# A change to a kernel

A Trainium2 kernel in Tile for eight cores. Each change is traced through the code before it is run; then its result is given, and at the end why.

## The inputs

From the reference program:

~~~python
D_MODEL = 1024
BATCH = 1
SEQ = 256
DEPTH = 2
HEAD_DIM = 64
D_MIX = D_MODEL
NSA_HEADS = (D_MIX // 2) // HEAD_DIM
NSA_KV_HEADS = 2
NSA_GROUP = NSA_HEADS // NSA_KV_HEADS
CMP_LEN = 32
CMP_STRIDE = 16
CMP_HIDDEN = 256
SLC_BLOCK = 64
SLC_TOPK = 16
WINDOW = 512
WIN_BLOCK = 128
SEL_QBLOCK = 64
N_BRANCH = 3
CONV_CH = D_MIX // 4
CONV_K = 31
RET_HEADS = (D_MIX // 4) // HEAD_DIM
RET_CHUNK = 128
ROPE_BASE = 10000.0
D_FF = ((8 * D_MODEL // 3 + 255) // 256) * 256
N_EXPERTS = 8
TOP_K = 2
MOE_BLOCK = 256
NSA_Q_W = NSA_HEADS * HEAD_DIM
NSA_KV_W = NSA_KV_HEADS * HEAD_DIM
NSA_GATE_W = NSA_HEADS * N_BRANCH
RET_W = RET_HEADS * HEAD_DIM
IN_SPLITS = (NSA_Q_W, NSA_KV_W, NSA_KV_W, NSA_KV_W, NSA_KV_W, NSA_KV_W, NSA_KV_W, NSA_GATE_W, 2 * CONV_CH, RET_W, RET_W, RET_W, RET_W)
D_IN = NSA_Q_W + 6 * NSA_KV_W + NSA_GATE_W + 2 * CONV_CH + 4 * RET_W
NEG_INF = -1e30
FORCE_SCORE = 1e9
EPS = 1e-6
kernel_name = 'hybrid_nsa_conformer_retention_moe'
def setup_float32(seed: int = 0) -> dict:
    key = jax.random.key(0)
    ks = jax.random.split(key, 20)
    L = DEPTH
    ND = (DEPTH + 1) // 2
    NM = DEPTH // 2
    nrm = lambda k, shape, s: jax.random.normal(k, shape, jnp.float32) * s
    return {
        'x': nrm(ks[0], (BATCH, SEQ, D_MODEL), 1.0),
        'ln_attn': 1.0 + nrm(ks[1], (L, D_MODEL), 0.1),
        'w_in': nrm(ks[2], (L, D_MODEL, D_IN), D_MODEL ** -0.5),
        'cmp_pe': nrm(ks[3], (L, 2, CMP_LEN, HEAD_DIM), 0.1),
        'cmp_w1': nrm(ks[4], (L, 2, CMP_LEN * HEAD_DIM, CMP_HIDDEN), (CMP_LEN * HEAD_DIM) ** -0.5),
        'cmp_w2': nrm(ks[5], (L, 2, CMP_HIDDEN, HEAD_DIM), CMP_HIDDEN ** -0.5),
        'conv_w': nrm(ks[6], (L, CONV_K, CONV_CH), CONV_K ** -0.5),
        'conv_b': nrm(ks[7], (L, CONV_CH), 0.02),
        'conv_ln_g': 1.0 + nrm(ks[8], (L, CONV_CH), 0.1),
        'conv_ln_b': nrm(ks[9], (L, CONV_CH), 0.02),
        'conv_pw': nrm(ks[10], (L, CONV_CH, CONV_CH), CONV_CH ** -0.5),
        'ret_gn': 1.0 + nrm(ks[11], (L, RET_W), 0.1),
        'w_out': nrm(ks[12], (L, D_MIX, D_MODEL), D_MIX ** -0.5),
        'ln_ffn': 1.0 + nrm(ks[13], (L, D_MODEL), 0.1),
        'ffn_w13': nrm(ks[14], (ND, D_MODEL, 2 * D_FF), D_MODEL ** -0.5),
        'ffn_w2': nrm(ks[15], (ND, D_FF, D_MODEL), D_FF ** -0.5),
        'router': nrm(ks[16], (NM, D_MODEL, N_EXPERTS), D_MODEL ** -0.5),
        'moe_w13': nrm(ks[17], (NM, N_EXPERTS, D_MODEL, 2 * D_FF), D_MODEL ** -0.5),
        'moe_w2': nrm(ks[18], (NM, N_EXPERTS, D_FF, D_MODEL), D_FF ** -0.5),
        'ln_final': 1.0 + nrm(ks[19], (D_MODEL,), 0.1),
    }
def setup_float32(seed=0):
    import zlib
    import numpy as np
    out = dict(_drawn_inputs(seed))
    spreads = {}
    factors = {'conv_ln_b': 3.084}
    for name, (base, spread) in spreads.items():
        noise = np.random.default_rng([zlib.crc32(name.encode()), seed]).standard_normal(out[name].shape)
        drawn = base * np.exp(spread * noise) if base else spread * noise
        out[name] = __import__('jax').numpy.asarray(drawn.astype(out[name].dtype))
    for name, factor in factors.items():
        out[name] = (out[name] * factor).astype(out[name].dtype)
    return out
def setup_inputs():
    return {k: jnp.asarray(v).astype(jnp.bfloat16) for k, v in setup_float32(0).items()}
~~~

## The kernel

This version passes the check below. Parts that the changes do not touch are left out, as marked.

~~~python
import numpy as np
import ml_dtypes
import concourse.bass as bass
from concourse import mybir
BF = mybir.dt.bfloat16
F32 = mybir.dt.float32
F16 = mybir.dt.float16
U32 = mybir.dt.uint32
I32 = mybir.dt.int32
A = mybir.AluOpType
AF = mybir.ActivationFunctionType
X = mybir.AxisListType.X
G8 = [list(range(8))]
ALL8 = ("core_a", "core_b", "hbm")
N1 = 96
N2 = 80
def input_shard_spec():
    return {
        "moe_w13": (None, ALL8, None, None),
        "moe_w2": (None, ALL8, None, None),
        "ffn_w2": (None, ALL8, None),
    }
def _tables():
# ... lines 24 to 41 left out
    rope = np.concatenate([np.tile(co, (4, 1)), np.concatenate([si, -si, si, -si], axis=0)], axis=1).astype(np.float16)
# ... lines 43 to 53 left out
def kernel(tc, ins, outs):
# ... lines 55 to 67 left out
    with tc.sbuf_pool(name="const", bufs=1) as cpool, \
# ... lines 69 to 73 left out
        def psum(shape, name):
            return pp.tile(shape, F32, name=name, tag="ps")
        dma = nc.sync.dma_start
        dma2 = nc.gpsimd.dma_start
        mm = nc.tensor.matmul
        V = nc.vector
        S = nc.scalar
        def act(out, in_, func, **kw):
            return nc.scalar.activation(out=out, in_=in_, func=func, **kw)
        nc.scalar.preload_act_table_set("natural_log_exp_and_others")
        ones_b = cpool.tile([128, 128], BF, name="ones_b")
        V.memset(ones_b[:], 1.0)
        ones_f = cpool.tile([128, 128], F32, name="ones_f")
        V.memset(ones_f[:], 1.0)
        ones_m = cpool.tile([128, 128], BF, name="ones_m")
        V.memset(ones_m[:], 1.0 / 256)
        epsn = cpool.tile([128, 2], F32, name="epsn")
        V.memset(epsn[:, 0:1], 1e-6)
        V.memset(epsn[:, 1:2], 1e-5)
        wz = cpool.tile([128, 512], F16, name="wz")
        V.memset(wz[:], 0.0)
        xf = opool.tile([128, 2, 1024], BF, name="xf", offset=33344)
        for a in range(2):
            dma(out=xf[:, a, :], in_=ins["x"][0, 128 * a:128 * a + 128, :])
        cb = cpool.tile([128, 833], BF, name="cb")
        dma(out=cb[:], in_=cb_d[:, :])
        xs = cpool.tile([32, 1024], BF, name="xs")
        dma(out=xs[:], in_=ins["x"][0, bass.ds(pid * 32, 32), :])
        rows = cpool.tile([104, 128], BF, name="rows")
        dma(out=rows[0:16, :], in_=ins["ln_attn"].rearrange("l (k p) -> (l k) p", p=128))
        dma(out=rows[40:104, :], in_=ins["cmp_pe"].rearrange("l v (j r) d -> (l v j) (r d)", r=2))
        dma2(out=rows[16:32, :], in_=ins["ln_ffn"].rearrange("l (k p) -> (l k) p", p=128))
        dma2(out=rows[32:40, :], in_=ins["ln_final"].rearrange("(k p) -> k p", p=128))
        crows = cpool.tile([8, 128], BF, name="crows")
# ... lines 108 to 113 left out
        ident_b = cb[:, 0:128]
        causal_b = cb[:, 128:256]
# ... lines 116 to 120 left out
        valid = cb[:, 832:833]
        gates = []
        cws = {}
        def after(inst):
            gates.append(inst)
        def bulk(out, in_):
            i = dma(out=out, in_=in_)
            if gates:
                tc.add_manual_dep(i.ins, gates[-1].ins.name,
                                  mybir.DependencyInfo(mybir.DependencyClass.Sync, mybir.DependencyReason.DATA),
                                  reason="keep bulk loads out of the exchanges' way")
            return i
        def load_win(l):
            w = opool.tile([128, 8, 739], BF, name=f"win{l}", offset=(17408, 61440)[l])
# ... lines 135 to 141 left out
            def more(n):
                for c0, m, d0 in todo[:n]:
                    bulk(out=w[:, :, d0:d0 + m], in_=s[:, :, bass.ds(c0, m)])
                del todo[:n]
                return w
            return more
        def load_cmp(l, part=(0, 1)):
            if l not in cws:
                cws[l] = (opool.tile([128, 2, 16, 64], BF, name=f"cw1_{l}", offset=(29248, 73280)[l]),
                          wpool.tile([64, 2, 64], BF, name=f"cw2_{l}"))
            w, w2 = cws[l]
            for v in part:
                bulk(out=w[:, v], in_=ins["cmp_w1"][l, v].rearrange("(j p) h -> p j h", p=128)[:, :, bass.ds(sub * 64, 64)])
                bulk(out=w2[:, v], in_=ins["cmp_w2"][l, v, bass.ds(sub * 64, 64), :])
            return w, w2
        def load_post(l):
            wo = opool.tile([96, 8, 1024], BF, name=f"wo{l}", offset=(45056, 17408)[l])
            wob = opool.tile([128, 2, 1024], BF, name=f"wob{l}", offset=(38016, 33792)[l])
            bulk(out=wob[:], in_=ins["w_out"][l, 512:768, :].rearrange("(m p) n -> p m n", p=128))
            bulk(out=wo[0:64], in_=ins["w_out"][l, 0:512, :].rearrange("(r p) n -> p r n", p=64))
            bulk(out=wo[64:96], in_=ins["w_out"][l, 768:1024, :].rearrange("(r p) n -> p r n", p=32))
            return wo, wob
# ... lines 164 to 167 left out
        rope = cpool.tile([128, 2, 256], F16, name="rope")
        dma(out=rope[:].rearrange("p a t -> p (a t)"), in_=rp_d[:, :])
        pc = cpool.tile([128, 392], F16, name="pc")
        dma(out=pc[:], in_=pc_d[bass.ds(pid, 1), :, :].rearrange("a p n -> (a p) n"))
        onehot = pc[:, 384:392]
        cwr = cpool.tile([64, 32], BF, name="cwr")
        gnb = cpool.tile([128, 2, 32], BF, name="gnb")
# ... lines 175 to 178 left out
        pwn = cpool.tile([128, 2, 2, 256], BF, name="pwn")
        dma2(out=pwn[:], in_=ins["conv_pw"].rearrange("l (j p) n -> p l j n", p=128))
        rt = cpool.tile([128, 8, 8], BF, name="rt")
        dma2(out=rt[:], in_=ins["router"][0].rearrange("(k p) e -> p k e", p=128))
        def load_ffn():
            fw = opool.tile([128, 8 * 704 + 3 * 1024], BF, name="fw", offset=0)
            fw13 = fw[:, 0:5632].rearrange("p (k n) -> p k n", k=8)
            fw2 = fw[:, 5632:8704].rearrange("p (m n) -> p m n", m=3)
            s13 = ins["ffn_w13"][0].rearrange("(k p) n -> p k n", p=128)
            for b in range(2):
                bulk(out=fw13[:, :, 352 * b:352 * b + 352], in_=s13[:, :, bass.ds(2816 * b + pid * 352, 352)])
            return fw13, fw2
        def load_ffn2(fw2):
            bulk(out=fw2[:, 0:2, :], in_=ins["ffn_w2"][0, 0:256, :].rearrange("(m p) n -> p m n", p=128))
            bulk(out=fw2[0:96, 2, :], in_=ins["ffn_w2"][0, 256:352, :])
# ... lines 194 to 196 left out
        def load_ew13(n):
            for h in range(half[0], half[0] + n):
                j, b = h // 2, h % 2
                if b == 1:
                    bulk(out=ew13[j][:, 1], in_=e13[:, :, 2816 + 256 * j:2816 + 256 * j + 256])
                    continue
                if j < 7:
                    t = wpool.tile([128, 2, 8, 256], BF, name=f"ew13_{j}")
                else:
                    t = opool.tile([128, 2, 8, 256], BF, name=f"ew13_{j}", offset=45056 + 8192 * (j - 7))
                bulk(out=t[:, 0], in_=e13[:, :, 256 * j:256 * j + 256])
                ew13.append(t)
            half[0] += n
        e2 = ins["moe_w2"][0, 0].rearrange("(m p) n -> p m n", p=128)
        ew2 = []
        def load_ew2():
            for u in range(2):
                t = opool.tile([128, 22, 512], BF, name=f"ew2_{u}", offset=22528 * u)
                for m in range(0, 22, 4):
                    n = min(4, 22 - m)
                    bulk(out=t[:, m:m + n, :], in_=e2[:, m:m + n, 512 * u:512 * u + 512])
                ew2.append(t)
        ident = cpool.tile([128, 128], F16, name="ident")
        V.tensor_copy(ident[:], ident_b)
        xT = apool.tile([128, 8, 32], F32, name="xT0", tag="xA")
# ... lines 222 to 226 left out
        colT = cpool.tile([128, 104], F32, name="colT")
# ... lines 228 to 230 left out
        peT = cpool.tile([128, 64], BF, name="peT")
        V.tensor_copy(peT[:], colT[:, 40:104])
        pwr = cpool.tile([128, 2, 2, 256], BF, name="pwr")
        lt = {}
        def conv_consts():
            rt32 = cpool.tile([128, 8, 8], F32, name="rt32")
            nc.gpsimd.tensor_copy(rt32[:], rt[:])
            cwT = cpool.tile([128, 18], F32, name="cwT")
# ... lines 239 to 246 left out
            ccol = cpool.tile([128, 2, 8], F32, name="ccol")
# ... lines 248 to 252 left out
            for l in range(2):
                t = cpool.tile([128, 8, 32], BF, name=f"wd{l}")
# ... lines 255 to 258 left out
        def pw_consts():
            selm = cpool.tile([128, 2, 64], BF, name="selm")
            V.tensor_copy(selm[:].rearrange("p m (r q) -> p m r q", r=4), ident_b.rearrange("p (r m q) -> p m r q", m=2, q=16))
            for l in range(2):
                p = psum([128, 2, 256], "p_pwr")
                for m in range(2):
                    for j in range(2):
                        mm(p[64 * j:64 * j + 64, m, :], lhsT=selm[:, m, :], rhs=pwn[:, l, j, :], start=True, stop=True)
                S.copy(out=pwr[:, l], in_=p[:])
        def rstd_of(out, in_, scale, eps_col, tmp):
            act(tmp, in_, AF.Ln, scale=scale, bias=eps_col)
            act(out, tmp, AF.Exp, scale=-0.5)
        def sync_dep(later, earlier):
            tc.add_manual_dep(later.ins, earlier.ins.name,
                              mybir.DependencyInfo(mybir.DependencyClass.Sync, mybir.DependencyReason.DATA),
                              reason="placed behind it")
        def behind(later, earlier):
            tc.add_manual_dep(later.ins, earlier.ins.name,
                              mybir.DependencyInfo(mybir.DependencyClass.NoSync, mybir.DependencyReason.DATA),
                              reason="order on one engine")
        def warm(after_i, n):
            p = psum([128, 512], "p_warm")
            for _ in range(n):
                sync_dep(mm(p[:], lhsT=ident[:], rhs=wz[:], start=True, stop=True), after_i)
        def tables(name, after_i):
            sync_dep(nc.scalar.preload_act_table_set(name), after_i)
        hl = []
        def norm(xT, gcol, name, want32=False):
            sq = tpool.tile([128, 8, 32], BF, name="sq")
            act(sq[:], xT[:], AF.Square)
            xg = tpool.tile([128, 8, 32], F32, name="xg")
# ... lines 290 to 294 left out
            r = tpool.tile([128, 2, 32], F32, name="rstd")
            rstd_of(r[:, 1, :], p[:], 1.0 / 1024, epsn[:, 0:1], r[:, 0, :])
            rb = r[:, 1, :].unsqueeze(1).to_broadcast([128, 8, 32])
            h = apool.tile([128, 8, 32], F16, name=f"h_{name}", tag="h")
            if want32:
                h32 = apool.tile([128, 8, 32], F32, name=f"h32_{name}")
# ... lines 301 to 304 left out
            return h
        def gather(src, dst, pattern):
            with tc.collective(replica_groups=G8, shared_outs=[dst], sems=1) as cc:
                inc = cc.remote_dma_broadcast_einops(dst, src, remote_sem=cc.sems[0], repeat=pattern)
                cc.wait_inc(cc.sems[0], inc, acquire=[dst])
        def exchange(src, dst, pattern):
            with tc.collective(replica_groups=G8, shared_outs=[dst], sems=1) as cc:
                inc = cc.remote_dma_broadcast_einops(dst, src, remote_sem=cc.sems[0], rearrange=pattern)
                cc.wait_inc(cc.sems[0], inc, acquire=[dst])
        def alltoall(src, dst):
            with tc.collective(replica_groups=G8, shared_outs=[dst], sems=1) as cc:
                inc = cc.remote_dma_broadcast_einops(dst, src, remote_sem=cc.sems[0], rearrange="R p S f -> S p R f")
                cc.wait_inc(cc.sems[0], inc, acquire=[dst])
        def all_tokens(h, name):
            ha = apool.tile([128, 8, 256], F16, name="ha_" + name, tag="ha")
            gather(h[:].rearrange("p k t -> p (k t)"), ha[:], "R p f -> S p R f")
            return ha
        def kview(ha, k):
            return ha[:, :, 32 * k:32 * k + 32]
        def v3(ap):
            return ap.rearrange("p (r t) -> p r t", r=8)
        def cmp_bias(l, cw1):
            p = psum([64, 2], "p_pe")
            for v in range(2):
                for j in range(16):
                    mm(p[:, v:v + 1], lhsT=cw1[:, v, j, :],
                       rhs=peT[:, 32 * l + 16 * v + j:32 * l + 16 * v + j + 1], start=(j == 0), stop=(j == 15))
            b = cpool.tile([64, 2], F32, name=f"peb{l}")
            V.tensor_copy(b[:], p[:])
            return b
        def mixer(l, xT, hv, hk, win, cmpw, post, peb, w_cks, w_csr, w_of):
            cw1, cw2 = cmpw
            def proj(c0, out, m):
                for k in range(8):
                    o, h = hv(out, k)
                    i = mm(o, lhsT=win[:, k, c0:c0 + m], rhs=h, start=(k == 0), stop=(k == 7))
                return i
# ... lines 342 to 346 left out
            c2 = apool.tile([128, 2, 256], F16, name=f"c2{l}", tag="c2")
# ... lines 348 to 357 left out
            qT = apool.tile([64, 256], F16, name=f"qT{l}", tag="qT")
            ksT = apool.tile([64, 256], F16, name=f"ksT{l}", tag="ksT")
            kwT = apool.tile([64, 256], F16, name=f"kwT{l}", tag="kwT")
# ... lines 361 to 371 left out
            ch = tpool.tile([64, 2, 15], F32, name="ch")
            V.tensor_tensor(out=ch[:], in0=pch[:, :, 0:15], in1=peb[:].unsqueeze(2).to_broadcast([64, 2, 15]), op=A.add)
            ce = tpool.tile([64, 2, 15], F32, name="ce")
# ... lines 375 to 377 left out
            ch16 = tpool.tile([64, 2, 15], F16, name="ch16")
            V.tensor_tensor(out=ch16[:], in0=ch[:], in1=ce[:], op=A.mult)
            pck = psum([64, 80], "p_ck")
            mm(pck[:, 0:15], lhsT=cw2[:, 0, :], rhs=ch16[:, 0, :], start=True, stop=True)
            mm(pck[0:15, 16:80], lhsT=ch16[:, 1, :], rhs=cw2[:, 1, :], start=True, stop=True)
            cks = apool.tile([64, 80], F32, name=f"cks{l}", tag="cks")
            nc.gpsimd.memset(cks[:], 0.0)
            V.tensor_copy(cks[:, 0:15], pck[:, 0:15])
            cks_i = V.tensor_copy(cks[0:15, 16:80], pck[0:15, 16:80])
            ckr = apool.tile([64, 8, 80], F32, name=f"ckr{l}", tag="ckr")
            gather(cks[:], ckr[:], "R p f -> S p R f")
            w_cks(cks_i)
            pA = psum([128, 256], "p_A")
            pB = psum([128, 512], "p_B")
            for b, kT in ((0, ksT), (1, kwT)):
                mm(pA[:, 128 * b:128 * b + 128], lhsT=ident_b, rhs=causal_b, start=True, stop=False)
                mm(pA[:, 128 * b:128 * b + 128], lhsT=qT[:, 0:128], rhs=kT[:, 0:128], start=False, stop=True)
            for b, kT in ((0, ksT), (1, kwT)):
                mm(pB[:, 256 * b:256 * b + 256], lhsT=qT[:, 128:256], rhs=kT[:], start=True, stop=False)
                mm(pB[:, 256 * b + 128:256 * b + 256], lhsT=ident_b, rhs=causal_b, start=False, stop=True)
            mx = tpool.tile([128, 2, 3], F32, name="mx")
            nmx = tpool.tile([128, 2, 3], F32, name="nmx")
            pr = tpool.tile([128, 800], F16, name="pr")
            sm = tpool.tile([128, 2, 3], F32, name="sm")
            def exps(segs):
                for src, c0, n, a, b in segs:
                    act(pr[:, c0:c0 + n], src, AF.Exp, scale=0.125, bias=nmx[:, a, b:b + 1], accum_out=sm[:, a, b:b + 1])
# ... lines 405 to 413 left out
            eg3 = tpool.tile([128, 2, 3], F32, name="eg3")
# ... lines 415 to 417 left out
            ec = tpool.tile([32, 256], F32, name="ec")
# ... lines 419 to 421 left out
            hc = apool.tile([128, 288], F16, name=f"hc{l}", tag="hc")
            nc.gpsimd.memset(hc[:], 0.0)
            hg = tpool.tile([32, 256], F16, name="hg")
            V.tensor_tensor(out=hg[:], in0=p2[64:96, :], in1=ec[:], op=A.mult)
            for q in range(4):
                nc.gpsimd.tensor_copy(hc[32 * q:32 * q + 32, 30 - q:286 - q], hg[:])
            p3 = psum([128, 256], "p_3")
            proj(384, p3[:], 128)
            rr = tpool.tile([128, 2, 256], F16, name="rr")
# ... lines 431 to 435 left out
            rqk = apool.tile([64, 2, 256], F16, name=f"rqk{l}", tag="rqk")
            S.copy(out=rqk[:], in_=prr[:])
            wt = tpool.tile([128, 2, 3], F32, name="wt")
            V.reciprocal(out=wt[:, :, 1:3], in_=sm[:, :, 1:3])
            V.tensor_tensor(out=wt[:, :, 1:3], in0=wt[:, :, 1:3], in1=eg3[:, :, 1:3], op=A.mult)
            dg = tpool.tile([128, 2, 3, 128], F16, name="dg")
            def diag(a, b):
                V.tensor_scalar(out=dg[:, a, b, :], in0=ident[:], scalar1=wt[:, a, b:b + 1], scalar2=None, op0=A.mult)
# ... lines 444 to 447 left out
            for i in range(8):
                mm(pcv[:], lhsT=lt["wd"][l][:, i, :], rhs=hc[:, 4 * i:4 * i + 256], start=(i == 0), stop=(i == 7))
            cx = tpool.tile([32, 256], F16, name="cx")
            act(cx[:], pcv[:], AF.Identity, bias=lt["cwT"][0:32, 16 + l:17 + l])
            pc2 = psum([16, 2, 256], "p_c2")
            for m in range(2):
                mm(pc2[:, m, :], lhsT=ident[0:32, 16 * m:16 * m + 16], rhs=cx[:], start=True, stop=True)
            csr = apool.tile([16, 8, 2, 32], F16, name=f"csr{l}", tag="csr")
            csr_i = S.copy(out=csr[:].rearrange("q s m t -> q m s t"), in_=pc2[:].rearrange("q m (s t) -> q m s t", s=8))
            cvr = apool.tile([128, 64], F16, name=f"cvr{l}", tag="cvr")
            exchange(csr[:].rearrange("q s m t -> q s (m t)"), cvr[:], "R q S f -> S (R q) f")
            mine = ckr[:, bass.ds(grp_v * 4, 4), :]
            cka = tpool.tile([64, 2, 80], F32, name="cka")
            V.tensor_tensor(out=cka[:], in0=mine[:, 0:2, :], in1=mine[:, 2:4, :], op=A.add)
            kcT = tpool.tile([64, 15], F16, name="kcT")
            vc = tpool.tile([15, 64], F16, name="vc")
# ... lines 464 to 469 left out
            V.reduce_max(out=mx[:, :, 0], in_=pC[:, :, 0:15], axis=X)
            V.tensor_scalar(out=nmx[:, :, 0], in0=mx[:, :, 0], scalar1=-0.125, scalar2=None, op0=A.mult)
            exps([(pC[:, 0, 0:15], 768, 15, 0, 0), (pC[:, 1, 0:15], 784, 15, 1, 0)])
            p4 = psum([128, 2, 224], "p_4")
            for a in range(2):
                for k in range(8):
                    behind(mm(p4[:, a, :], lhsT=hk[:, k, 128 * a:128 * a + 128], rhs=win[:, k, 512:736], start=(k == 0), stop=(k == 7)), pc_i)
# ... lines 477 to 479 left out
            rpt = tpool.tile([128, 384], F16, name="rpt")
            V.tensor_tensor(out=rpt[:], in0=prs[:], in1=pc[:, 0:384], op=A.mult)
            vv = apool.tile([128, 2, 192], F16, name=f"vv{l}", tag="vv")
            S.copy(out=vv[:], in_=p4[:, :, 0:192])
            eg = tpool.tile([128, 2, 32], F32, name="eg")
# ... lines 485 to 487 left out
            sg = tpool.tile([128, 2, 32], F32, name="sg")
# ... lines 489 to 494 left out
            pt = apool.tile([128, 2, 384], F16, name=f"pt{l}", tag="pt")
# ... lines 496 to 513 left out
            cd = tpool.tile([128, 2, 32], F32, name="cd")
            V.tensor_tensor(out=cd[:], in0=cvr[:].rearrange("p (m t) -> p m t", m=2),
                            in1=pmu[:].unsqueeze(1).to_broadcast([128, 2, 32]), op=A.subtract)
            cq = tpool.tile([128, 2, 32], BF, name="cq")
# ... lines 518 to 526 left out
            ptc = tpool.tile([15, 256], F16, name="ptc")
            S.copy(out=ptc[:], in_=pTc[:])
            st = tpool.tile([128, 2, 6], F32, name="st")
            mv = tpool.tile([128, 2, 2], F32, name="mv")
# ... lines 531 to 533 left out
            rs = tpool.tile([128, 2, 2], F32, name="rs")
            rstd_of(rs[:, 1, :], mv[:, :, 1], 1.0, epsn[:, 1:2], rs[:, 0, :])
            ro = tpool.tile([128, 2, 32], F32, name="ro")
            ro16 = tpool.tile([128, 2, 32], F16, name="ro16")
# ... lines 538 to 541 left out
            of = apool.tile([96, 256], F16, name=f"of{l}", tag="of")
# ... lines 543 to 545 left out
            for a in range(2):
                mm(prt[:, 128 * a:128 * a + 128], lhsT=ro16[:, a, :], rhs=ident[:], start=True, stop=True)
            of2_i = V.tensor_copy(of[64:96, :], prt[:])
            fr = apool.tile([96, 8, 32], F16, name=f"fr{l}", tag="fr")
            exchange(of[:].rearrange("p (s t) -> p s t", s=8), fr[:], "R p S f -> S p R f")
            w_of(of2_i)
            if l == 0:
                pw_consts()
            warm(of_i, 8)
            ls = tpool.tile([128, 2, 32], F32, name="lns")
            rstd_of(ls[:, 1, :], pva[:], 1.0, epsn[:, 1:2], ls[:, 0, :])
            z = tpool.tile([128, 3, 2, 32], F32, name="z")
# ... lines 558 to 566 left out
            u16 = tpool.tile([128, 2, 32], F16, name="u16")
# ... lines 568 to 572 left out
            t16 = tpool.tile([128, 2, 32], F16, name="t16")
# ... lines 574 to 579 left out
            xc = apool.tile([128, 8, 32], F32, name=f"xc{l}", tag="xc")
# ... lines 581 to 585 left out
            xn = apool.tile([128, 8, 32], F32, name=f"xm{l}", tag="xB")
            V.tensor_tensor(out=xn[:], in0=xc[:], in1=py[:], op=A.add)
            return xn
        def reduce_back(xT, ysrc, name, tag="xA", last=None):
            yr = apool.tile([128, 8, 256], F16, name="yr_" + name, tag="hk")
            if last is not None:
                warm(last, 7)
            alltoall(ysrc[:], yr[:])
            p = psum([128, 256], "p_yr")
            for r in range(8):
                i = mm(p[:], lhsT=ident[:], rhs=yr[:, r, :], start=(r == 0), stop=(r == 7))
            xn = apool.tile([128, 8, 32], F32, name="xr_" + name, tag=tag)
            V.tensor_tensor(out=xn[:].rearrange("p k t -> p (k t)"), in0=xT[:].rearrange("p k t -> p (k t)"), in1=p[:], op=A.add)
            return xn
        def swiglu(pab, out, n):
            s = tpool.tile([128, 256], F32, name="sil", bufs=2)
            act(s[0:n, 0:pab.shape[2]], pab[:, 0, :], AF.Silu)
            return V.tensor_tensor(out=out, in0=s[0:n, 0:pab.shape[2]], in1=pab[:, 1, :], op=A.mult)
        warm(first, 3)
        ss = cpool.tile([128, 4], F32, name="ss")
        jk = apool.tile([128, 2, 1024], BF, name="jk", tag="ysrc")
        act(jk[:, 0, :], xf[:, 0, :], AF.Square, accum_out=ss[:, 0:1])
        V.scalar_tensor_tensor(out=jk[:, 1, :], in0=xf[:, 1, :], scalar=1.0, in1=xf[:, 1, :], op0=A.mult, op1=A.mult,
                               accum_out=ss[:, 1:2])
        rstd_of(ss[:, 2:4], ss[:, 0:2], 1.0 / 1024, epsn[:, 0:1], ss[:, 0:2])
        xr = apool.tile([128, 2, 1024], F16, name="xr", tag="ha")
        V.tensor_scalar(out=xr[:, 0, :], in0=xf[:, 0, :], scalar1=ss[:, 2:3], scalar2=None, op0=A.mult)
        act(xr[:, 1, :], xf[:, 1, :], AF.Copy, scale=ss[:, 3:4])
        hk = apool.tile([128, 8, 256], F16, name="hk_0", tag="hk")
# ... lines 615 to 626 left out
        ld = {}
        def hv1(out, k, a=None):
            if a is None:
                return v3(out), kview(ha, k)
            return out.rearrange("p (r t) -> p r t", r=4), ha[:, 4 * a:4 * a + 4, 32 * k:32 * k + 32]
        def load_some(n):
            def go(i):
                after(i)
                load_ew13(n)
            return go
        def cks0(i):
            after(i)
            ld["post"] = load_post(0)
            ld["win1"] = load_win(1)
            ld["win1"](2)
        def csr0(i):
            after(i)
            ld["fw"] = load_ffn()
            load_ffn2(ld["fw"][1])
        def of0(i):
            after(i)
            ld["cmp1"] = load_cmp(1)
            load_ew13(2)
        def hv0(out, k, a=None):
            return (out, hk[:, k, :]) if a is None else (out, hk[:, k, 128 * a:128 * a + 128])
        xT = mixer(0, xT, hv0, hk, win0, cmp0, lambda: ld["post"], None, cks0, csr0, of0)
# ... lines 653 to 658 left out
        fa = apool.tile([128, 3, 256], F16, name="fa")
        for i, n in ((0, 128), (1, 128), (2, 96)):
            p = psum([128, 2, 256], "p_f")
            for b in range(2):
                for k in range(8):
                    m_ = mm(v3(p[0:n, b, :]), lhsT=fw13[:, k, 352 * b + 128 * i:352 * b + 128 * i + n], rhs=kview(ha, k),
                            start=(k == 0), stop=(k == 7))
            m_ = swiglu(p[0:n], fa[0:n, i, :], n)
        tables("natural_log_exp_and_others", m_)
        ysrc = apool.tile([128, 8, 8, 32], F16, name="ysrc0", tag="ysrc")
        for n2 in range(4):
            p = psum([128, 2, 256], "p_y")
            for u in range(2):
                n = 2 * n2 + u
                for i, kk in ((0, 128), (1, 128), (2, 96)):
                    last = mm(p[:, u, :], lhsT=fw2[0:kk, i, 128 * n:128 * n + 128], rhs=fa[0:kk, i, :], start=(i == 0), stop=(i == 2))
            eng = S.copy if n2 % 2 == 0 else V.tensor_copy
            y_i = eng(out=ysrc[:, :, 2 * n2:2 * n2 + 2, :].rearrange("p s u t -> p u s t"), in_=p[:].rearrange("p u (s t) -> p u s t", s=8))
        after(y_i)
        load_ew13(2)
# ... lines 679 to 682 left out
        hk1 = apool.tile([128, 8, 256], F16, name="hk_1", tag="hk")
# ... lines 684 to 691 left out
        hs = apool.tile([16, 2, 1024], F16, name="hs", tag="ha")
# ... lines 693 to 696 left out
        lg = tpool.tile([48, 8], F32, name="lg")
        m1 = tpool.tile([48, 8], F32, name="m1")
        i1 = tpool.tile([48, 8], U32, name="i1")
        f1 = tpool.tile([48, 2], F32, name="f1")
        oh = tpool.tile([48, 2, 8], F32, name="oh")
        gt = tpool.tile([48, 4], F32, name="gt")
        gs = apool.tile([16, 2, 8], F16, name="gs")
        V.tensor_copy(lg[:], plg[:])
        V.max(out=m1[:], in_=lg[:])
        V.tensor_tensor(out=gt[:, 0:1], in0=m1[:, 1:2], in1=m1[:, 0:1], op=A.subtract)
        tables("silu_and_others", act(gt[:, 1:2], gt[:, 0:1], AF.Exp))
        V.max_index(out=i1[:], in_max=m1[:], in_values=lg[:])
        V.tensor_scalar(out=gt[:, 2:3], in0=gt[:, 1:2], scalar1=1.0, scalar2=None, op0=A.add)
        V.tensor_copy(f1[:], i1[:, 0:2])
        V.reciprocal(out=gt[:, 2:3], in_=gt[:, 2:3])
        V.tensor_tensor(out=gt[:, 3:4], in0=gt[:, 1:2], in1=gt[:, 2:3], op=A.mult)
# ... lines 713 to 717 left out
        for u in range(2):
            for a in range(2):
                p = psum([16, 512], "p_tr")
                for k in range(4):
                    i = mm(p[:, 128 * k:128 * k + 128], lhsT=h[:, 4 * u + k, 16 * a:16 * a + 16], rhs=ident[:], start=True, stop=True)
                eng = V.tensor_copy if (u, a) == (1, 0) else S.copy
                eng(out=hs[:, a, 512 * u:512 * u + 512], in_=p[:])
        warm(i, 9)
        hx = apool.tile([128, 2, 1024], F16, name="hx", tag="hk")
        gx = apool.tile([128, 2, 8], F16, name="gx")
        with tc.collective(replica_groups=G8, shared_outs=[hx[:], gx[:]], sems=2) as cc:
            inc0 = cc.remote_dma_broadcast_einops(hx[:].rearrange("q a d -> q (a d)"), hs[:].rearrange("q a d -> q (a d)"),
                                                  remote_sem=cc.sems[0], repeat="R q f -> S (R q) f")
            inc1 = cc.remote_dma_broadcast_einops(gx[:].rearrange("q a d -> q (a d)"), gs[:].rearrange("q a d -> q (a d)"),
                                                  remote_sem=cc.sems[1], repeat="R q f -> S (R q) f")
            cc.wait_inc(cc.sems[0], inc0, acquire=[hx[:]])
            cc.wait_inc(cc.sems[1], inc1, acquire=[gx[:]])
        ms = apool.tile([128, 2], BF, name="ms")
        ge = apool.tile([128, 2], F32, name="ge")
        mine = gx[:, :, bass.ds(pid_v, 1)].rearrange("p a o -> p (a o)")
        after(V.tensor_scalar(out=ms[:], in0=mine, scalar1=0.0, scalar2=None, op0=A.is_gt))
# ... lines 739 to 746 left out
        pos = apool.tile([128, 2], F32, name="pos")
        V.tensor_copy(pos[:], pp_[:, 0:2])
        cnt = apool.tile([128, 1], I32, name="cnt")
        V.tensor_copy(cnt[:], pp_[:, 2:3])
        def pick(base, n, tag):
            sel = apool.tile([128, 2, n], F16, name=f"sel{tag}", tag="sel")
            selg = apool.tile([128, 2, n], F16, name=f"selg{tag}", tag="selg")
            selT = apool.tile([n, 256], F16, name=f"selT{tag}", tag="selT" + tag[0])
            xe = tpool.tile([128, 8, n], F16, name=f"xe{tag}", tag="z")
            for a in range(2):
                V.tensor_scalar(out=sel[:, a, :], in0=iota[:, base:base + n], scalar1=pos[:, a:a + 1], scalar2=ms32[:, a:a + 1],
                                op0=A.is_equal, op1=A.mult)
            for a in range(2):
                V.tensor_scalar(out=selg[:, a, :], in0=iota[:, base:base + n], scalar1=pos[:, a:a + 1], scalar2=ge[:, a:a + 1],
                                op0=A.is_equal, op1=A.mult)
            for u in range(2):
                p = psum([128, 4, n], "p_g")
                for k in range(4):
                    for a in range(2):
                        mm(p[:, k, :], lhsT=hx[:, a, 512 * u + 128 * k:512 * u + 128 * k + 128], rhs=sel[:, a, :],
                           start=(a == 0), stop=(a == 1))
                eng = S.copy if u == 0 else V.tensor_copy
                eng(out=xe[:, 4 * u:4 * u + 4, :], in_=p[:])
            p = psum([n, 2, 128], "p_sT")
            for a in range(2):
                mm(p[:, a, :], lhsT=selg[:, a, :], rhs=ident[:], start=True, stop=True)
            V.tensor_copy(selT[:], p[:].rearrange("p a t -> p (a t)"))
            return xe, selT
        def hidden(xe, n, tag):
            ea = tpool.tile([128, 22, n], F16, name=f"ea{tag}", tag="ls" if tag == "a" else "eab")
            for i in range(22):
                p = psum([128, 2, n], "p_e")
                for b in range(2):
                    for k in range(8):
                        mm(p[:, b, :], lhsT=ew13[i // 2][:, b, k, 128 * (i % 2):128 * (i % 2) + 128], rhs=xe[:, k, :],
                           start=(k == 0), stop=(k == 7))
                m_ = swiglu(p[:], ea[:, i, :], 128)
            return ea, m_
        def project(ea, n, u, tag):
            py = psum([n, 512], "p_ye")
            for i in range(22):
                mm(py[:], lhsT=ea[:, i, :], rhs=ew2[u][:, i, :], start=(i == 0), stop=(i == 21))
            ye = tpool.tile([n, 512], F16, name=f"ye{u}{tag}", tag=("pr", "prw")[u])
            S.copy(out=ye[:, 0:256], in_=py[:, 0:256])
            V.tensor_copy(ye[:, 256:512], py[:, 256:512])
            return ye
        def tokens(ap):
            return ap.rearrange("p (a s q) -> p s a q", a=2, s=8)
        ms32 = apool.tile([128, 2], F32, name="ms32")
        V.tensor_copy(ms32[:], ms[:])
        ysx = apool.tile([128, 8, 256], F16, name="ysx", tag="ha")
        nc.gpsimd.memset(ysx[:], 0.0)
        xe, selT = pick(0, N1, "a")
        ea, m_ = hidden(xe, N1, "a")
        many = nc.values_load(cnt[0:1, 0:1], engines=[mybir.EngineType.PE, mybir.EngineType.Activation, mybir.EngineType.DVE],
                              min_val=0, max_val=256)
        with tc.If(many > N1):
            for r in range(2):
                xe2, selT2 = pick(N1 + N2 * r, N2, f"b{r}")
# ... lines 806 to 813 left out
        tables("natural_log_exp_and_others", m_)
        xn = apool.tile([128, 8, 32], F32, name="xr_1", tag="xA")
        yrs = []
        ysrc2 = apool.tile([128, 2, 8, 4, 32], F16, name="ysrc1", tag="ysrc")
        for u in range(2):
            ysrc = ysrc2[:, u]
            ye = project(ea, N1, u, "a")
            for n in range(4):
                p = psum([128, 256], "p_sc")
                mm(p[:], lhsT=ident[:], rhs=ysx[:, 4 * u + n, :], start=True, stop=False)
                last = mm(p[:], lhsT=ye[:, 128 * n:128 * n + 128], rhs=selT[:], start=False, stop=True)
                o = ysrc[:, :, n, :].rearrange("p s (a q) -> p s a q", a=2)
                if n % 2 == 0:
                    S.copy(out=o, in_=tokens(p[:]))
                else:
                    V.tensor_copy(o, tokens(p[:]))
            yr = apool.tile([128, 8, 128], F16, name=f"yr_1{u}", tag=("hk", "ckr")[u])
# ... lines 831 to 839 left out
        sq = tpool.tile([128, 8, 32], BF, name="sq")
        xg = tpool.tile([128, 8, 32], BF, name="xgf")
# ... lines 842 to 848 left out
        rf = tpool.tile([32, 2], F32, name="rf")
        rstd_of(rf[:, 1:2], pss[:], 1.0 / 1024, epsn[0:32, 0:1], rf[:, 0:1])
        for u in range(2):
            os_ = apool.tile([32, 512], BF, name=f"os{u}")
            for v in range(2):
                p = psum([32, 256], "p_tr")
                for k in range(2):
                    mm(p[:, 128 * k:128 * k + 128], lhsT=xg[:, 4 * u + 2 * v + k, :], rhs=ident_b, start=True, stop=True)
                if v == 0:
                    act(os_[:, 0:256], p[:], AF.Copy, scale=rf[:, 1:2])
                else:
                    V.tensor_scalar(out=os_[:, 256:512], in0=p[:], scalar1=rf[:, 1:2], scalar2=None, op0=A.mult)
            oa = opool.tile([32, 8, 512], BF, name=f"oa{u}", offset=45056 + 8192 * u)
            gather(os_[:], oa[:], "R p f -> S p R f")
            dma(out=outs[0][0][:, 512 * u:512 * u + 512].rearrange("(r p) d -> p r d", p=32), in_=oa[:])
~~~

## The check

Each version is built for the chip and then run in the instruction-level simulator with its race detector on. The run must end, and the outputs must be finite and agree with the reference within bounds. A version can fail by a data race, a semaphore race, a deadlock, NaN or inf, wrong values, a read of memory that it has not written, or a refusal by the build. The simulator fills memory that was never written with NaN and refuses most reads of bytes that still belong to an earlier tile. Tile gives a tile its slot at its first write; tiles of one tag take their slots in the order in which the code first writes them, while other ready work may be reordered; a deadlock over slots is found when the kernel is built.

## Change 1, to the kernel above

~~~diff
--- before.py
+++ after.py
@@ -121,12 +121,12 @@
         valid = cb[:, 832:833]
         gates = []
         cws = {}
-        def after(inst):
-            gates.append(inst)
+        def after(*inst):
+            gates[:] = inst
         def bulk(out, in_):
             i = dma(out=out, in_=in_)
-            if gates:
-                tc.add_manual_dep(i.ins, gates[-1].ins.name,
+            for g in gates:
+                tc.add_manual_dep(i.ins, g.ins.name,
                                   mybir.DependencyInfo(mybir.DependencyClass.Sync, mybir.DependencyReason.DATA),
                                   reason="keep bulk loads out of the exchanges' way")
             return i
@@ -377,8 +377,17 @@
             V.reciprocal(out=ce[:], in_=ce[:])
             ch16 = tpool.tile([64, 2, 15], F16, name="ch16")
             V.tensor_tensor(out=ch16[:], in0=ch[:], in1=ce[:], op=A.mult)
+            pA = psum([128, 256], "p_A")
+            pB = psum([128, 512], "p_B")
+            for b, kT in ((0, ksT), (1, kwT)):
+                mm(pA[:, 128 * b:128 * b + 128], lhsT=ident_b, rhs=causal_b, start=True, stop=False)
+                mm(pA[:, 128 * b:128 * b + 128], lhsT=qT[:, 0:128], rhs=kT[:, 0:128], start=False, stop=True)
+            for b, kT in ((0, ksT), (1, kwT)):
+                mm(pB[:, 256 * b:256 * b + 256], lhsT=qT[:, 128:256], rhs=kT[:], start=True, stop=False)
+                sc_i = mm(pB[:, 256 * b + 128:256 * b + 256], lhsT=ident_b, rhs=causal_b, start=False, stop=True)
             pck = psum([64, 80], "p_ck")
-            mm(pck[:, 0:15], lhsT=cw2[:, 0, :], rhs=ch16[:, 0, :], start=True, stop=True)
+            ck_i = mm(pck[:, 0:15], lhsT=cw2[:, 0, :], rhs=ch16[:, 0, :], start=True, stop=True)
+            behind(ck_i, sc_i)
             mm(pck[0:15, 16:80], lhsT=ch16[:, 1, :], rhs=cw2[:, 1, :], start=True, stop=True)
             cks = apool.tile([64, 80], F32, name=f"cks{l}", tag="cks")
             nc.gpsimd.memset(cks[:], 0.0)
@@ -387,14 +396,6 @@
             ckr = apool.tile([64, 8, 80], F32, name=f"ckr{l}", tag="ckr")
             gather(cks[:], ckr[:], "R p f -> S p R f")
             w_cks(cks_i)
-            pA = psum([128, 256], "p_A")
-            pB = psum([128, 512], "p_B")
-            for b, kT in ((0, ksT), (1, kwT)):
-                mm(pA[:, 128 * b:128 * b + 128], lhsT=ident_b, rhs=causal_b, start=True, stop=False)
-                mm(pA[:, 128 * b:128 * b + 128], lhsT=qT[:, 0:128], rhs=kT[:, 0:128], start=False, stop=True)
-            for b, kT in ((0, ksT), (1, kwT)):
-                mm(pB[:, 256 * b:256 * b + 256], lhsT=qT[:, 128:256], rhs=kT[:], start=True, stop=False)
-                mm(pB[:, 256 * b + 128:256 * b + 256], lhsT=ident_b, rhs=causal_b, start=False, stop=True)
             mx = tpool.tile([128, 2, 3], F32, name="mx")
             nmx = tpool.tile([128, 2, 3], F32, name="nmx")
             pr = tpool.tile([128, 800], F16, name="pr")
@@ -424,7 +425,7 @@
             hg = tpool.tile([32, 256], F16, name="hg")
             V.tensor_tensor(out=hg[:], in0=p2[64:96, :], in1=ec[:], op=A.mult)
             for q in range(4):
-                nc.gpsimd.tensor_copy(hc[32 * q:32 * q + 32, 30 - q:286 - q], hg[:])
+                V.tensor_copy(hc[32 * q:32 * q + 32, 30 - q:286 - q], hg[:])
             p3 = psum([128, 256], "p_3")
             proj(384, p3[:], 128)
             rr = tpool.tile([128, 2, 256], F16, name="rr")
@@ -449,6 +450,11 @@
                 mm(pcv[:], lhsT=lt["wd"][l][:, i, :], rhs=hc[:, 4 * i:4 * i + 256], start=(i == 0), stop=(i == 7))
             cx = tpool.tile([32, 256], F16, name="cx")
             act(cx[:], pcv[:], AF.Identity, bias=lt["cwT"][0:32, 16 + l:17 + l])
+            p4 = psum([128, 2, 224], "p_4")
+            def proj4(a):
+                return [mm(p4[:, a, :], lhsT=hk[:, k, 128 * a:128 * a + 128], rhs=win[:, k, 512:736], start=(k == 0), stop=(k == 7))
+                        for k in range(8)]
+            p40 = proj4(0)
             pc2 = psum([16, 2, 256], "p_c2")
             for m in range(2):
                 mm(pc2[:, m, :], lhsT=ident[0:32, 16 * m:16 * m + 16], rhs=cx[:], start=True, stop=True)
@@ -470,10 +476,8 @@
             V.reduce_max(out=mx[:, :, 0], in_=pC[:, :, 0:15], axis=X)
             V.tensor_scalar(out=nmx[:, :, 0], in0=mx[:, :, 0], scalar1=-0.125, scalar2=None, op0=A.mult)
             exps([(pC[:, 0, 0:15], 768, 15, 0, 0), (pC[:, 1, 0:15], 784, 15, 1, 0)])
-            p4 = psum([128, 2, 224], "p_4")
-            for a in range(2):
-                for k in range(8):
-                    behind(mm(p4[:, a, :], lhsT=hk[:, k, 128 * a:128 * a + 128], rhs=win[:, k, 512:736], start=(k == 0), stop=(k == 7)), pc_i)
+            for i in proj4(1):
+                behind(i, pc_i)
             prs = psum([128, 384], "p_rs")
             mm(prs[:, 0:256], lhsT=rqk[:, 1, 0:128], rhs=rqk[:, 0, :], start=True, stop=True)
             mm(prs[:, 256:384], lhsT=rqk[:, 1, 128:256], rhs=rqk[:, 0, 128:256], start=True, stop=True)
@@ -548,10 +552,10 @@
             of2_i = V.tensor_copy(of[64:96, :], prt[:])
             fr = apool.tile([96, 8, 32], F16, name=f"fr{l}", tag="fr")
             exchange(of[:].rearrange("p (s t) -> p s t", s=8), fr[:], "R p S f -> S p R f")
-            w_of(of2_i)
+            w_of(of_i, of2_i)
             if l == 0:
                 pw_consts()
-            warm(of_i, 8)
+            warm(of_i, 3)
             ls = tpool.tile([128, 2, 32], F32, name="lns")
             rstd_of(ls[:, 1, :], pva[:], 1.0, epsn[:, 1:2], ls[:, 0, :])
             z = tpool.tile([128, 3, 2, 32], F32, name="z")
@@ -630,8 +634,8 @@
                 return v3(out), kview(ha, k)
             return out.rearrange("p (r t) -> p r t", r=4), ha[:, 4 * a:4 * a + 4, 32 * k:32 * k + 32]
         def load_some(n):
-            def go(i):
-                after(i)
+            def go(*i):
+                after(*i)
                 load_ew13(n)
             return go
         def cks0(i):
@@ -643,8 +647,8 @@
             after(i)
             ld["fw"] = load_ffn()
             load_ffn2(ld["fw"][1])
-        def of0(i):
-            after(i)
+        def of0(*i):
+            after(*i)
             ld["cmp1"] = load_cmp(1)
             load_ew13(2)
         def hv0(out, k, a=None):
@@ -664,7 +668,6 @@
                     m_ = mm(v3(p[0:n, b, :]), lhsT=fw13[:, k, 352 * b + 128 * i:352 * b + 128 * i + n], rhs=kview(ha, k),
                             start=(k == 0), stop=(k == 7))
             m_ = swiglu(p[0:n], fa[0:n, i, :], n)
-        tables("natural_log_exp_and_others", m_)
         ysrc = apool.tile([128, 8, 8, 32], F16, name="ysrc0", tag="ysrc")
         for n2 in range(4):
             p = psum([128, 2, 256], "p_y")
@@ -674,6 +677,8 @@
                     last = mm(p[:, u, :], lhsT=fw2[0:kk, i, 128 * n:128 * n + 128], rhs=fa[0:kk, i, :], start=(i == 0), stop=(i == 2))
             eng = S.copy if n2 % 2 == 0 else V.tensor_copy
             y_i = eng(out=ysrc[:, :, 2 * n2:2 * n2 + 2, :].rearrange("p s u t -> p u s t"), in_=p[:].rearrange("p u (s t) -> p u s t", s=8))
+            if n2 == 2:
+                tables("natural_log_exp_and_others", y_i)
         after(y_i)
         load_ew13(2)
         ld["peb"] = cmp_bias(1, ld["cmp1"][0])
@@ -704,7 +709,7 @@
         V.tensor_copy(lg[:], plg[:])
         V.max(out=m1[:], in_=lg[:])
         V.tensor_tensor(out=gt[:, 0:1], in0=m1[:, 1:2], in1=m1[:, 0:1], op=A.subtract)
-        tables("silu_and_others", act(gt[:, 1:2], gt[:, 0:1], AF.Exp))
+        act(gt[:, 1:2], gt[:, 0:1], AF.Exp)
         V.max_index(out=i1[:], in_max=m1[:], in_values=lg[:])
         V.tensor_scalar(out=gt[:, 2:3], in0=gt[:, 1:2], scalar1=1.0, scalar2=None, op0=A.add)
         V.tensor_copy(f1[:], i1[:, 0:2])
@@ -721,7 +726,8 @@
                 for k in range(4):
                     i = mm(p[:, 128 * k:128 * k + 128], lhsT=h[:, 4 * u + k, 16 * a:16 * a + 16], rhs=ident[:], start=True, stop=True)
                 eng = V.tensor_copy if (u, a) == (1, 0) else S.copy
-                eng(out=hs[:, a, 512 * u:512 * u + 512], in_=p[:])
+                h_i = eng(out=hs[:, a, 512 * u:512 * u + 512], in_=p[:])
+        tables("silu_and_others", h_i)
         warm(i, 9)
         hx = apool.tile([128, 2, 1024], F16, name="hx", tag="hk")
         gx = apool.tile([128, 2, 8], F16, name="gx")
@@ -786,9 +792,8 @@
             py = psum([n, 512], "p_ye")
             for i in range(22):
                 mm(py[:], lhsT=ea[:, i, :], rhs=ew2[u][:, i, :], start=(i == 0), stop=(i == 21))
-            ye = tpool.tile([n, 512], F16, name=f"ye{u}{tag}", tag=("pr", "prw")[u])
-            S.copy(out=ye[:, 0:256], in_=py[:, 0:256])
-            V.tensor_copy(ye[:, 256:512], py[:, 256:512])
+            ye = tpool.tile([n, 512], F16, name=f"ye{u}{tag}", tag=("pr", "prw")[u] if tag == "a" else "yeb")
+            S.copy(out=ye[:], in_=py[:])
             return ye
         def tokens(ap):
             return ap.rearrange("p (a s q) -> p s a q", a=2, s=8)
@@ -798,6 +803,7 @@
         nc.gpsimd.memset(ysx[:], 0.0)
         xe, selT = pick(0, N1, "a")
         ea, m_ = hidden(xe, N1, "a")
+        ye = project(ea, N1, 0, "a")
         many = nc.values_load(cnt[0:1, 0:1], engines=[mybir.EngineType.PE, mybir.EngineType.Activation, mybir.EngineType.DVE],
                               min_val=0, max_val=256)
         with tc.If(many > N1):
@@ -811,22 +817,24 @@
                         mm(p[:], lhsT=ye2[:, 128 * n:128 * n + 128], rhs=selT2[:], start=True, stop=True)
                         o = ysx[:, 4 * u + n, :]
                         V.tensor_tensor(out=o, in0=p[:], in1=o, op=A.add)
-        tables("natural_log_exp_and_others", m_)
         xn = apool.tile([128, 8, 32], F32, name="xr_1", tag="xA")
         yrs = []
         ysrc2 = apool.tile([128, 2, 8, 4, 32], F16, name="ysrc1", tag="ysrc")
         for u in range(2):
             ysrc = ysrc2[:, u]
-            ye = project(ea, N1, u, "a")
+            if u == 1:
+                ye = project(ea, N1, 1, "a")
             for n in range(4):
                 p = psum([128, 256], "p_sc")
                 mm(p[:], lhsT=ident[:], rhs=ysx[:, 4 * u + n, :], start=True, stop=False)
                 last = mm(p[:], lhsT=ye[:, 128 * n:128 * n + 128], rhs=selT[:], start=False, stop=True)
                 o = ysrc[:, :, n, :].rearrange("p s (a q) -> p s a q", a=2)
-                if n % 2 == 0:
+                if u == 1 and n % 2 == 0:
                     S.copy(out=o, in_=tokens(p[:]))
                 else:
-                    V.tensor_copy(o, tokens(p[:]))
+                    c_i = V.tensor_copy(o, tokens(p[:]))
+                if u + n == 0:
+                    tables("natural_log_exp_and_others", c_i)
             yr = apool.tile([128, 8, 128], F16, name=f"yr_1{u}", tag=("hk", "ckr")[u])
             alltoall(ysrc[:].rearrange("p s n t -> p s (n t)"), yr[:])
             yrs.append(yr)
@@ -848,16 +856,21 @@
                 mm(pss[:], lhsT=sq[:, k, :], rhs=ones_b[:, 0:1], start=(k == 0), stop=(k == 7))
         rf = tpool.tile([32, 2], F32, name="rf")
         rstd_of(rf[:, 1:2], pss[:], 1.0 / 1024, epsn[0:32, 0:1], rf[:, 0:1])
+        oss = [apool.tile([32, 512], BF, name=f"os{u}") for u in range(2)]
+        oas = [opool.tile([32, 8, 512], BF, name=f"oa{u}", offset=45056 + 8192 * u) for u in range(2)]
         for u in range(2):
-            os_ = apool.tile([32, 512], BF, name=f"os{u}")
             for v in range(2):
                 p = psum([32, 256], "p_tr")
                 for k in range(2):
                     mm(p[:, 128 * k:128 * k + 128], lhsT=xg[:, 4 * u + 2 * v + k, :], rhs=ident_b, start=True, stop=True)
                 if v == 0:
-                    act(os_[:, 0:256], p[:], AF.Copy, scale=rf[:, 1:2])
+                    act(oss[u][:, 0:256], p[:], AF.Copy, scale=rf[:, 1:2])
                 else:
-                    V.tensor_scalar(out=os_[:, 256:512], in0=p[:], scalar1=rf[:, 1:2], scalar2=None, op0=A.mult)
-            oa = opool.tile([32, 8, 512], BF, name=f"oa{u}", offset=45056 + 8192 * u)
-            gather(os_[:], oa[:], "R p f -> S p R f")
-            dma(out=outs[0][0][:, 512 * u:512 * u + 512].rearrange("(r p) d -> p r d", p=32), in_=oa[:])
+                    V.tensor_scalar(out=oss[u][:, 256:512], in0=p[:], scalar1=rf[:, 1:2], scalar2=None, op0=A.mult)
+        with tc.collective(replica_groups=G8, shared_outs=[oas[0][:], oas[1][:]], sems=2) as cc:
+            inc = [cc.remote_dma_broadcast_einops(oas[u][:], oss[u][:], remote_sem=cc.sems[u], repeat="R p f -> S p R f")
+                   for u in range(2)]
+            for u in range(2):
+                cc.wait_inc(cc.sems[u], inc[u], acquire=[oas[u][:]])
+        for u in range(2):
+            dma(out=outs[0][0][:, 512 * u:512 * u + 512].rearrange("(r p) d -> p r d", p=32), in_=oas[u][:])
~~~

### Trace

1. Hunks in diff order.
- `after(*inst)` replaces the `gates` list contents, and `bulk` adds one Sync dependency per gate.
- pA and pB with their eight matmuls move ahead of pck, and `behind(ck_i, sc_i)` is added (PSUM tag "ps").
- Four copies into `hc` go from gpsimd to `V`.
- p4 is created before pc2. Its a=0 half runs there, and its a=1 half stays behind `pc_i`.
- `w_of(of_i, of2_i)` passes two instructions; warm count 8 becomes 3; `load_some` and `of0` take `*i`.
- Activation set loads move: ffn to `n2 == 2`, router to after `h_i`, expert to after `c_i`.
- `ye` is copied by one `S.copy`; tag "yeb" is new for the If branch; `project(ea, N1, 0, "a")` moves before the If.
- The u=0 scatter copies all go to `V`.
- The two final gathers merge into one collective with two semaphores.

2. Gates. Before, `gates[-1]` was the only dependency. Now `gates[:] = inst` keeps the same list object that `bulk` closes over. `after(y_i)` gives one entry, so one dependency. `after(*i)` in `of0` gives two, of_i and of2_i, both traced before the call `w_of(of_i, of2_i)`. of_i comes from the left-out lines 543 to 545, but `warm(of_i, 8)` already read that name. The loads are only held longer. Could the hold make a cycle? `load_cmp(1)` and `load_ew13(2)` wait on copies into `of`, and nothing printed that feeds `of` in layer 0 reads cw1_1 or those ew13 tiles. Layer 1's call sits in left-out lines; the printed factory `load_some` does accept two arguments.

3. pA and pB. Operands are qT, ksT, kwT, ident_b and causal_b. qT, ksT and kwT are created at lines 358 to 360, and their writers are in left-out lines above the insertion point, since the compression chain follows them. Suspicion: the first matmul of pA for b=1 (ident_b, causal_b) needs no projection result. Could it run before the b=0 accumulate and clear that group's bits? The Trainium skill's PSUM page says a `first_mm` clears the whole bank on its quadrants, so that would drop the mask for b=0. Earlier the first write of pA had to follow the first write of pck, which hid such a wait; that shelter is now gone. However, pA is one tile in one bank, and Tile keeps two TensorE accesses of one bank within a tensor in queue order. The b=1 start is therefore issued after the b=0 accumulate.

4. pB by hand. b=0 starts columns 0:256, then adds causal on 128:256; b=1 starts 256:512, then adds on 384:512. The second start clears bits only after group 0 is complete. 512 fp32 is 2048 bytes, exactly one bank. `sc_i` ends as the b=1 add, and ck_i is placed behind it on the same engine. Nothing that leads to sc_i reads pck, cks or ckr, so this edge closes no cycle.

5. PSUM slots around pck. pA and pB are released by the `exps` and maxima after them, which need nmx, mx and sm, besides pr to write. Columns 1 and 2 of those come from pA and pB themselves; column 0 uses pC later. p2 stays live until `hg`, and hg needs p2 and ec, neither of which needs pck. No release waits on a later tile here.

6. `V.tensor_copy(hc[32 * q:32 * q + 32, 30 - q:286 - q], hg[:])`. q=0 writes partitions 0-31, columns 30:286; q=1 32-63, 29:285; q=3 96-127, 27:283. `hc` is 288 wide, so all are in bounds. The operands are fp16, so odd columns are aligned to the 2-byte element. There is one SBUF input, so the vector page's two-input quadrant hazard cannot have this copy as its first instruction. A neighbour may be one: `hg` takes in0 from PSUM and in1 from SBUF, so it has a single SBUF tensor input. The gpsimd memset of `hc` overlaps the writes, and Tile tracks that write-after-write.

7. p4. `proj4(0)` reads hk[:, k, 0:128] and win[:, k, 512:736]. Both are mixer arguments, and the same slices were read later before. Are they written before this point in code? Both are passed complete at the call, and `proj(384, ...)` reads the same win tile just above. The eight a=0 matmuls form one group; the a=1 start clears the same bank (448 fp32, 1792 bytes) afterwards, in queue order. The halves do not accumulate across each other.

8. p4's slot life. It is now held from before pc2 until `vv` and the gate reads. Tiles first written in between are pc2, those of lines 464 to 469 including pC, and prs. Could p4's release need a tile that waits for p4's slot? That would take about as many intervening tiles as the pool has slots. The pool's `bufs` is in left-out lines; the tiles visible in that span are few, and pA, pB, pcv and pc2 are all releasable without p4. `pc_i` does not read p4. No printed line makes the loop.

9. Activation sets. In the ffn loop `n2 == 2` makes y_i an `S.copy`. That copy reads matmuls over every fa slice, so all Silu operations precede it. Copy is in every set. In the router loop the last (u, a) is (1, 1), so h_i is bound. Suspicion: the gt Exp no longer orders the silu load, so might Exp run after it? The Exp is earlier in code and has only a short vector chain ahead of it, while h_i needs all four transposes. If the order did flip, the ScalarE page says a compiler pass puts a load before an activation that needs one; that would cost time. How the preload call interacts with that pass is not stated, so this remains a small doubt.

10. Expert set load. For u=0, n=0 the condition `u == 1 and n % 2 == 0` is false, so c_i is set before `if u + n == 0`. This comes after the If block, and instructions outside cannot interleave with the block. The If's Silu operations precede it, since `c_i` reads p, whose first matmul reads `ysx`, which the If body writes.

11. Early `project`. It reads ea and ew2[0]. `load_ew2()` is called in left-out lines. Is ew2 populated here? The If body traced right below also projected through ew2, which suggests it was filled ahead, but the call itself is unseen. ye0a takes tag "pr" and lives across the If. The If formerly reused "pr" and "prw" for its own ye tiles, which would have fought over the live slot. Now those use "yeb" when `tag == "a"` is false. Within the If, the tile for u=0 is read by its matmuls before u=1 writes. ye1a takes "prw" after the If. `ye` for u=0 is the one bound before the If, and the If binds ye2, so the name survives.

12. Space. "yeb" is 512 × 2 = 1024 bytes per buffer. The opening lines of these pools are left out, so a sum is not formed here. os0 and os1 keep the same names and pool. oa0 at 45056 and oa1 at 53248 take 8192 bytes each and are disjoint.

13. Single `S.copy(out=ye[:], in_=py[:])`. py is [n, 512] fp32 in one bank, the output is fp16 in SBUF, which is legal on ScalarE. The V copies for u=0 use the same views that odd n used.

14. Final collective. oss[u] gets columns 0:256 from `act` and 256:512 from `V`, both before its broadcast. Each broadcast has its own semaphore, cc.sems[0] or [1], and each wait acquires its own oas tile. The output DMAs follow both waits. Could one semaphore be met by the other broadcast? No: `remote_sem=cc.sems[u]` pairs with `wait_inc(cc.sems[u], inc[u])`, the form already used for hx and gx. oa0 and oa1 lie over ew13_7 and ew13_8, whose last readers are the hidden matmuls before the output stage.

15. Weighing. No certain fault is found. The riskiest new accesses are the ye0a slot across the If, closed by the "yeb" tag, and the early pA groups, closed by queue order within one bank. Remaining doubts are pool space for 1 KiB, PSUM slot count around p4, and the Exp against the silu load. The forecast is a pass.

Verdict before the run: it passes the check (chance of passing: 82 in 100).

### Result

The version passed the check.

## Why change 1 passed

A near version deadlocked:

~~~text
concourse.bass_interp.DeadlockException: Deadlock detected!
Tile yr_10_3234 (needed by I-3235, InstRemoteDMABroadcastHostgenTriggerAnt from kernel.py::315) is waiting for a slot of tag 'hk' of pool 'act' (bufs=1); all of that tag's slots are held by hx_1568.
Tile ye0b0_2617 (needed by I-2120, BassTileConditionalBlock from kernel.py::809) is waiting for a slot of tag 'pr' of pool 'tmp' (bufs=1); all of that tag's slots are held by ye0a_2106.
If the tiles on a line above must be live at the same time, raise bufs= for their tag or give some of them another tag.
[cut]
~~~

From that version to this one:

~~~diff
--- before.py
+++ after.py
@@ -793,5 +793,5 @@
             for i in range(22):
                 mm(py[:], lhsT=ea[:, i, :], rhs=ew2[u][:, i, :], start=(i == 0), stop=(i == 21))
-            ye = tpool.tile([n, 512], F16, name=f"ye{u}{tag}", tag=("pr", "prw")[u])
+            ye = tpool.tile([n, 512], F16, name=f"ye{u}{tag}", tag=("pr", "prw")[u] if tag == "a" else "yeb")
             S.copy(out=ye[:], in_=py[:])
             return ye
~~~

The risky spot is `ye = project(ea, N1, 0, "a")`, moved ahead of `with tc.If(many > N1):`. The tile it returns is read by the `p_sc` matmuls after the If, so it holds its slot across the whole block.

In the near version `project` used `tag=("pr", "prw")[u]` for every call. The message prints "pr" with `bufs=1`. The If block then needed ye0b0 in "pr" while ye0a held it, and ye0a's last readers stand behind the If. The conditional block is scheduled as one unit, and ye0a's readers follow the matmuls that read `ysx`, which the block writes, so neither side could move. The message names exactly this pair: ye0b0 waits for the slot held by ye0a. Its other line, yr_10 waiting for tag 'hk' held by hx, is likely a consequence: hx is read by `pick` inside the same stuck block.

The line that prevents it is `tag=("pr", "prw")[u] if tag == "a" else "yeb"`. The arm's tiles take a slot that no tile live across the If holds. In the kernel before the change both "a" projections ran after the If, so the arm's tiles in "pr" and "prw" had their reads behind them by then.

The rule comes from the message: tiles live at the same time need more bufs or another tag.

On a chip. No chip run of this version is shown, and a pass in the simulator leaves that open.

The trace in hindsight. The forecast was right. Step 11 decided it: it saw that ye0a "lives across the If" and that the arm's reuse of "pr" would fight over the slot, and closed it with "yeb".

Step 11 is loose on "prw": ye1a comes after the If, so only "pr" held a live tile.

Tile orders two TensorE accesses to one PSUM bank within a tensor by queue order only.

Step 14 says "The output DMAs follow both waits", which is too strong. `cc.wait_inc` executes nothing by default; it makes this core's later reads and writes of the acquired buffer wait for the count. The DMA that reads `oas[u]` therefore waits for `cc.sems[u]`, which is all it needs.

Step 9 says "That copy reads matmuls over every fa slice, so all Silu operations precede it"; that holds, since each `p_y` group reads the three slices.

The pass settles for the build and simulator the doubts on 1 KiB of pool space and the slots around p4. Steps 2, 8, 11 and 12 leaned on left-out lines: of_i, the pool's bufs, `load_ew2()` and the pool total.

To carry over. When a tile's first write moves ahead of a conditional block and its reads stay behind it, check that nothing inside the block needs a slot of the same tag with `bufs=1`.
